# A change to a kernel

A Trainium2 kernel in raw Bass. Each change is traced through the code before it is run; then its result is given, and at the end why.

## The inputs

From the reference program:

~~~python
D_MODEL = 1024
BATCH = 1
SEQ = 512
DEPTH = 1
DEC_BATCH = 8
DEC_SEQ = 4
PAST_LEN = 2048
PAGE_SIZE = 128
HEAD_DIM = 64
N_Q_HEADS = 16
N_KV_HEADS = 2
GQA_GROUP = N_Q_HEADS // N_KV_HEADS
WINDOW = 128
ROPE_THETA = 10000.0
POOL_WIDTH = D_MODEL
POOL_WINDOWS = (2, 4, 8, 16)
N_POOL_GROUPS = len(POOL_WINDOWS)
POOL_GROUP_WIDTH = POOL_WIDTH // N_POOL_GROUPS
POOL_STATE_LEN = max(POOL_WINDOWS) - 1
N_EXPERT_GROUPS = 4
EXPERTS_PER_GROUP = 8
N_EXPERTS = N_EXPERT_GROUPS * EXPERTS_PER_GROUP
TOP_K_INNER = 2
D_EXPERT = 512
MOE_BLOCK = 128
RMS_EPS = 1e-6
Q_W = N_Q_HEADS * HEAD_DIM
KV_W = N_KV_HEADS * HEAD_DIM
OFF_K = Q_W
OFF_V = OFF_K + KV_W
OFF_U = OFF_V + KV_W
OFF_GA = OFF_U + POOL_WIDTH
OFF_GP = OFF_GA + D_MODEL
IN_W = OFF_GP + D_MODEL
kernel_name = 'hybrid_swa_sink_pool_hmoe_step'
_drawn_inputs = setup_inputs
def setup_inputs(seed: int = 0) -> dict:
    key = jax.random.key(seed)
    ks = jax.random.split(key, 24)
    L = DEPTH
    C = POOL_GROUP_WIDTH
    nrm = lambda k, shape, scale: jax.random.normal(k, shape, jnp.float32) * scale
    return {
        'x_prompt': nrm(ks[0], (BATCH, SEQ, D_MODEL), 1.0),
        'x_sample': nrm(ks[1], (DEC_BATCH, DEC_SEQ, D_MODEL), 1.0),
        'cache_k': nrm(ks[2], (L, DEC_BATCH, WINDOW, N_KV_HEADS, HEAD_DIM), 1.0),
        'cache_v': nrm(ks[3], (L, DEC_BATCH, WINDOW, N_KV_HEADS, HEAD_DIM), 1.0),
        'state_pool': nrm(ks[4], (L, DEC_BATCH, POOL_STATE_LEN, POOL_WIDTH), 1.0),
        'norm_mix_g': 1.0 + nrm(ks[5], (L, D_MODEL), 0.05),
        'w_in': nrm(ks[6], (L, D_MODEL, IN_W), D_MODEL ** -0.5),
        'q_norm_g': 1.0 + nrm(ks[7], (L, HEAD_DIM), 0.05),
        'k_norm_g': 1.0 + nrm(ks[8], (L, HEAD_DIM), 0.05),
        'attn_sinks': nrm(ks[9], (L, N_Q_HEADS), 1.0),
        'w_attn_branch': nrm(ks[10], (L, Q_W, D_MODEL), Q_W ** -0.5),
        'pool_mix_w': nrm(ks[11], (L, N_POOL_GROUPS, C, C), C ** -0.5),
        'pool_scale': 1.0 + nrm(ks[12], (L, POOL_WIDTH), 0.1),
        'w_pool_branch': nrm(ks[13], (L, POOL_WIDTH, D_MODEL), POOL_WIDTH ** -0.5),
        'w_out': nrm(ks[14], (L, D_MODEL, D_MODEL), D_MODEL ** -0.5),
        'norm_ffn_g': 1.0 + nrm(ks[15], (L, D_MODEL), 0.05),
        'w_route_group': nrm(ks[16], (L, D_MODEL, N_EXPERT_GROUPS), D_MODEL ** -0.5),
        'b_route_group': nrm(ks[17], (L, N_EXPERT_GROUPS), 0.01),
        'w_route_expert': nrm(ks[18], (L, D_MODEL, N_EXPERTS), D_MODEL ** -0.5),
        'b_route_expert': nrm(ks[19], (L, N_EXPERTS), 0.01),
        'w_expert_gate': nrm(ks[20], (L, N_EXPERTS, D_MODEL, D_EXPERT), D_MODEL ** -0.5),
        'w_expert_up': nrm(ks[21], (L, N_EXPERTS, D_MODEL, D_EXPERT), D_MODEL ** -0.5),
        'w_expert_down': nrm(ks[22], (L, N_EXPERTS, D_EXPERT, D_MODEL), D_EXPERT ** -0.5),
    }
def setup_inputs(seed=0):
    import zlib
    import numpy as np
    out = dict(_drawn_inputs(seed))
    spreads = {}
    factors = {'q_norm_g': 3.873, 'attn_sinks': 4.606, 'b_route_group': 6.363, 'b_route_expert': 5.149}
    for name, (base, spread) in spreads.items():
        noise = np.random.default_rng([zlib.crc32(name.encode()), seed]).standard_normal(out[name].shape)
        drawn = base * np.exp(spread * noise) if base else spread * noise
        out[name] = __import__('jax').numpy.asarray(drawn.astype(out[name].dtype))
    for name, factor in factors.items():
        out[name] = (out[name] * factor).astype(out[name].dtype)
    return out
~~~

## The kernel

This version passes the check below. Parts that the changes do not touch are left out, as marked.

~~~python
from contextlib import ExitStack
import numpy as np
import concourse.bass as bass
from concourse import mybir
ALU = mybir.AluOpType
ACT = mybir.ActivationFunctionType
AX_X = mybir.AxisListType.X
F32 = mybir.dt.float32
BF16 = mybir.dt.bfloat16
U32 = mybir.dt.uint32
I32 = mybir.dt.int32
P = 128
D = 1024
KD = D // P
SEQ = 512
DEC_B, DEC_S = 8, 4
DEC = DEC_B * DEC_S
T = SEQ + DEC
NT = 5
ROWS = [P, P, P, P, DEC]
# ... lines 21 to 23 left out
NKV, NI = 2, 8
# ... lines 25 to 31 left out
NE = NG * EG
DE = 512
JX, JH = D // P, DE // P
C = 64
ROWS_SORTED = 2 * T
NOV = (ROWS_SORTED - 1) // C
# ... lines 38 to 43 stand in the diff
ORDER = [4, 0, 1, 2, 3]
UP = 16
USEG = UP + DEC_S
UW = UP + SEQ + DEC_B * USEG
CONST = {}
_at = 0
for _name, _n in (("ident", 128), ("cos", NT * 32), ("sin", NT * 32), ("dec_mask", 4 * 160),
# ... lines 51 to 56 left out
def constants():
# ... lines 58 to 63 left out
    for row in range(P):
        bb, s = row // 64, row % DEC_S
# ... lines 66 to 93 left out
def above(eng, sem, value):
    if isinstance(value, int) and value <= 0:
        return
    eng.wait_ge(sem, value)
def build(nc, a, o):
    with ExitStack() as ctx:
        def sb(name, shape, dt=F32):
            return ctx.enter_context(nc.sbuf_tensor(name, shape, dt))
        def sem(name):
            return ctx.enter_context(nc.semaphore(name))
# ... lines 104 to 114 left out
        r_bias = sb("r_bias", [P, NG + NE])
        stat = sb("stat", [P, 3, NT])
# ... lines 117 to 123 stand in the diff
                return v
            names = "abcd"[:len(shape)]
            return v.rearrange(f"p ({' '.join(names)}) -> p {' '.join(names)}", **dict(zip(names, shape)))
        def area(at, *shape):
            n = int(np.prod(shape))
            assert at + n <= ARENA
            return split(arena[:, at:at + n], shape)
        hT = area(0, KD, T)
        kT = area(48768, T)
        win_sum = [area(49312 + s * UW, UW) for s in range(2)]
        hU = area(7616, KD, T)
        mixedT = area(7616, KD, T)
        pooledT = area(15232, KD, T)
        gp = merged = pooledT
        qT = area(19584, KD, T)
        attnT = qT
        uT = area(27200, KD, UW)
# ... lines 141 to 160 left out
        ones_f = area(14400, P)
# ... lines 162 to 172 left out
        x_dec = const[:, CONST["cos"][0]:CONST["cos"][0] + D]
        SPLITS = 44160
        split_rows = split(area(SPLITS, 3 * 3 * D // 2).bitcast(BF16), (3, 3, D))
        split_dec = area(SPLITS + 3 * 3 * D // 2, D // 2).bitcast(BF16)
        last_rows = area(49280, D)
# ... lines 178 to 183 left out
        dec_x2T = area(51328, KD, DEC)
        SCRATCH, SCRATCH_END = 52352, 52608
# ... lines 186 to 191 stand in the diff
        y_rows = [area(50304, D)[64 * s:64 * s + C, :] for s in range(2)]
        xT = [area(13888 + s * 512, JX, C) for s in range(2)]
# ... lines 194 to 208 left out
        list_i = sb("list_i", [C, NE], U32)
# ... lines 210 to 214 left out
        ps = ctx.enter_context(nc.psum_tensor("ps", [P, 8, 512], F32))
# ... lines 216 to 221 stand in the diff
        g_in = sem("g_in")
# ... lines 223 to 229 stand in the diff
        kv_rest = sem("kv_rest")
# ... lines 231 to 248 left out
        c11_taken = sem("c11_taken")
# ... lines 250 to 254 left out
        c22_taken = sem("c22_taken")
# ... lines 256 to 262 stand in the diff
        dve_own = sem("dve_own")
        ssq_ready = sem("ssq_ready")
# ... lines 265 to 309 left out
        dec_written = sem("dec_written")
        half_moved = [sem(f"half_moved{b}") for b in range(4)]
        last_written = sem("last_written")
        item_ready = sem("item_ready")
        chunk_in = [sem(f"chunk_in{s}") for s in range(N_CHUNK)]
        last_up = [sem(f"last_up{j}") for j in range(JX // 2)]
# ... lines 316 to 318 left out
        lower_ready = sem("lower_ready")
# ... lines 320 to 325 stand in the diff
        ga_used = sem("ga_used")
# ... lines 327 to 345 left out
        def kind(n):
# ... lines 347 to 389 left out
        def take_probsT(eng, copy, k):
            eng.wait_ge(pT_ready, k + 1)
            above(eng, o_ready, turns[k][0])
            copy(probsT[k % 4], ps[:, 4 - 4 * (k % 2), :]).then_inc(pT_taken[k % 2], 1)
# ... lines 394 to 415 left out
        LAST = 2 * NT - 2
        def x_half(h):
            return last_rows[:, h // LAST * 512:(h // LAST + 1) * 512] if h % 4 == 0 else x_halves[(h - 1) % 4]
        def half_cols(v, h):
            j, c = half_of(h)
            t = ORDER[j]
            return v[t * P:(t + 1) * P, c * 512:(c + 1) * 512]
        SPLIT_HALVES = [h for h in range(LAST) if h == 0 or h % 4]
        def high_words(v):
            return v.bitcast(BF16).rearrange("p (n two) -> p two n", two=2)[:, 1, :]
        def split_parts(h):
            j, c = half_of(h)
            if h == 0:
                own = slice(0, DEC)
                return [(x_dec[own, cols], rest[DEC * n:DEC * (n + 1), :], split_dec[own, cols], split_dec[DEC:2 * DEC, cols],
# ... lines 431 to 436 stand in the diff
        def up_no(e, h):
# ... lines 438 to 443 left out
        def w_up(n):
            return area(CHUNK_AT[n % N_CHUNK], JX // 2, 2, DE)
        def w_down(n):
            return area(CHUNK_AT[n % N_CHUNK], JH, D)
        PIECES = 4
# ... lines 449 to 452 left out
        def piece(n, q):
            rows = area(CHUNK_AT[n % N_CHUNK], PIECES, 4096 // PIECES)[:, q]
            part, e = chunk_of[n]
            if part < 2:
                return rows, a["w_gu"][expert_at(e), part][:, q].rearrange("p u n -> p (u n)")
# ... lines 458 to 466 stand in the diff
            def k_major(v):
# ... lines 468 to 484 left out
            sp.dma_start(x_first[3], a["x"][3 * P:SEQ, :]).then_inc(x_in[3], 16)
            for q in range(4):
                sp.dma_start(x_first[4][DEC * q:DEC * (q + 1), :], a["x"][SEQ:, :]).then_inc(x_in[4], 16)
# ... lines 488 to 500 left out
            sp.dma_start(uT[:, :, UP + SEQ:], a["state_T"]).then_inc(state_in, 16)
# ... lines 502 to 524 left out
            sp.dma_start(x_dec[0:DEC, :], a["x"][SEQ:, :]).then_inc(x_dec_in, 16)
            for h in range(1, 5):
                sp.dma_start(x_half(h), half_cols(a["x"], h)).then_inc(half_in[h - 1], 16)
            sp.dma_start(x_half(LAST), half_cols(a["x"], LAST)).then_inc(last_half_in, 16)
            def load_chunk(n):
                part, e = chunk_of[n]
                if part < 2:
                    sp.dma_start(w_up(n), a["w_gu"][expert_at(e), part]).then_inc(chunk_in[n % N_CHUNK], 16)
# ... lines 533 to 538 left out
            sp.wait_ge(out_ready, half_no(NT - 1, 0) + 1)
            load_chunk(EARLY)
# ... lines 541 to 546 stand in the diff
                part, e = chunk_of[n - N_CHUNK]
                if in_pieces(n):
                    for q in range(PIECES):
                        if q < PIECES - 1:
                            sp.wait_ge(first_pieces, part * (PIECES - 1) + q + 1)
                        else:
                            sp.wait_ge((ga_used, gu_ready)[part], 1)
                        rows, source = piece(n, q)
                        sp.dma_start(rows, source).then_inc(chunk_in[n % N_CHUNK], 16)
                    continue
                sp.wait_ge((ga_used, gu_ready, dn_ready)[part], e + 1)
                if n == up_no(NE - 1, 1):
                    for j in range(JX // 2):
# ... lines 560 to 568 left out
            with sp.If(n_item > 0):
                with sp.Fori(0, n_item) as i:
                    expert = sp.value_load(item_i[0:1, bass.ds(i, 1)], min_val=0, max_val=NE - 1)
                    for h in range(2):
                        sp.dma_start(w_up(h), a["w_gu"][bass.ds(expert, 1), h].squeeze(0)).then_inc(chunk_in[h], 16)
                    sp.dma_start(w_down(2), a["w_ed"][bass.ds(expert, 1)].squeeze(0)).then_inc(chunk_in[2], 16)
# ... lines 575 to 577 left out
                sp.wait_ge(y_out[s], 16 * (NE // 2))
        @block.gpsimd
# ... lines 580 to 591 stand in the diff
            pool.dma_start(o["us"], a["state"][:, DEC_S:, :]).then_inc(nu_out, 16)
            pool.wait_ge(rot_ready, NT)
# ... lines 594 to 596 left out
            pool.dma_start(o["ks"][:, WIN - DEC_S:, :], k_rows[0:DEC, 4, :]).then_inc(kv_out, 16)
            pool.dma_start(o["vs"][:, WIN - DEC_S:, :], v_rows[0:DEC, 4, :]).then_inc(kv_out, 16)
            pool.wait_ge(ssq_ready, NT)
            pool.memset(uT[:, :, 0:UP], 0.0).then_inc(zeros_set, 1)
            pool.wait_ge(c12_act, 4)
# ... lines 602 to 617 stand in the diff
                    pool.wait_ge(rest_ready, h)
                    pool.dma_start(x_half(h + 3), half_cols(a["x"], h + 3)).then_inc(half_moved[h - 2], 16)
            def add_y(index, s):
                pool.indirect_dma_start(
# ... lines 622 to 633 stand in the diff
                add_y(list_i[:, e:e + 1], e % 2)
            pool.wait_ge(item_ready, 1)
# ... lines 636 to 648 left out
        def _(act):
            def copy(out, in_):
                return act.activation(out, in_, ACT.Copy)
            act.wait_ge(zeros_set, 1)
# ... lines 653 to 660 left out
            for n in range(3 * NT):
                u, t = n // NT, tile_of[n]
                r, s, bank = ROWS[t], n % 2, 4 + n % 4
# ... lines 664 to 668 left out
                above(act, rot_ready, n - 1)
                parts = 1 if t < NT - 1 else 2 if u == 0 else 4
                m = w // parts
                for q in range(parts):
                    ins = act.activation(z_sq[s][0:r, q * m:(q + 1) * m], ps[q * r:(q + 1) * r, bank, 0:m], ACT.Square,
                                         scale=stat[q * r:(q + 1) * r, 2, t:t + 1])
                ins.then_inc(z_sq_ready, 1)
# ... lines 676 to 682 stand in the diff
                                       scale=stat[rows, 2, t:t + 1])
                for q in range(parts):
                    ins = act.activation(z_raw[s][0:r, q * m:(q + 1) * m], ps[q * r:(q + 1) * r, bank, 0:m], ACT.Copy,
# ... lines 686 to 690 left out
            def keep_p1(n):
                act.wait_ge(prod_ready, done[(n, "1")])
                above(act, c21_taken, min(n - 1, 12))
                above(act, unit_merged, n - 1 - 12)
                copy(kept[n % 2][0], ps[:, banks(n)[0], 0:HALF]).then_inc(p1_kept, 1)
            def keep_u2(n):
                act.wait_ge(prod_ready, done[(n, "6")])
                copy(kept[n % 2][1], ps[:, banks(n)[0], 0:HALF]).then_inc(u2_kept, 1)
            def keep_u4(n):
# ... lines 700 to 702 left out
                copy(kept[n % 2][0], ps[:, banks(n)[0], 0:HALF]).then_inc(u4_kept, 1)
            def take_c12(n):
                m, bank = tiles_of(n)[0], banks(n)[0]
                act.wait_ge(prod_ready, done[(n, "3")])
                if kind(n) == U:
# ... lines 708 to 710 left out
                    copy(split(uT[:, m, UP + SEQ:], (DEC_B, USEG))[:, :, UP:],
                         split(ps[:, bank, SEQ - HALF:HALF], (DEC_B, DEC_S))).then_inc(c12_act, 1)
# ... lines 713 to 720 left out
                copy(out, ps[:, bank, 0:HALF]).then_inc(c12_act, 1)
# ... lines 722 to 744 left out
            def take_heads(i):
                act.wait_ge(o_ready, i + 1)
                if i == DECODE:
                    out = attnT[:, :, SEQ:].rearrange("p i (b s) -> p b i s", s=DEC_S)
                    copy(out, split(ps[:, 5, 0:256], (DEC_B, NI, DEC_S))).then_inc(o_taken, 1)
                    return
                b, g = group(i)[0:2]
                copy(attnT[:, 4 * g:4 * g + 4, b * P:(b + 1) * P], split(ps[:, 5, :], (4, P))).then_inc(o_taken, 1)
# ... lines 753 to 800 left out
            def gate_a(m):
                act.wait_ge(c12_act, 8)
                act.wait_ge(c21_taken, 8)
                act.activation(uT[:, m, 0:T], uT[:, m, 0:T], ACT.Sigmoid).then_inc(sig_ga, 1)
# ... lines 805 to 839 left out
            def take_turned(h):
                act.wait_ge(turned, h + 1)
                above(act, logit_ready, h - 1)
                if h == 0:
                    copy(dec_x2T, split(ps[:, 4, 0:KD * DEC], (KD, DEC))).then_inc(x2T_taken, 1)
                    return
                copy(x2T[(h - 1) % 2], split(ps[:, 4, :], (4, P))).then_inc(x2T_taken, 1)
# ... lines 847 to 870 left out
            def take_hidT(e, s):
                act.wait_ge(hidT_ready, e + 1)
                copy(hidT[s], split(ps[:, 4, s * JH * C:(s + 1) * JH * C], (JH, C))).then_inc(hidT_taken, 1)
            def do_silu(e, s, scale):
                act.wait_ge(gu_ready, e + 1)
                if isinstance(e, int) and e == 0:
# ... lines 877 to 880 left out
            def take_y(e, s, turn):
                act.wait_ge(dn_ready, e + 1)
# ... lines 883 to 898 stand in the diff
                s = e % 2
                take_hidT(e - 1, 1 - s)
                if e == NE - 1:
# ... lines 902 to 908 stand in the diff
            act.wait_ge(item_ready, 1)
            n_item = act.value_load(n_item_i[0:1, 0:1], min_val=0, max_val=NOV)
# ... lines 911 to 917 stand in the diff
        @block.vector
        def _(dve):
            own = [0]
            def link(ins):
                own[0] += 1
                ins.then_inc(dve_own, 1)
                dve.wait_ge(dve_own, own[0])
# ... lines 925 to 964 left out
                dve.tensor_copy(before_bf, cc("before"))
# ... lines 966 to 1055 left out
            def take_c11(n):
# ... lines 1057 to 1060 left out
                if kind(n) == U:
                    tt(uT[:, m, UP:UP + HALF], y, p1, ALU.add).then_inc(c11_taken, 1)
                elif kind(n) == GA:
                    dve.wait_ge(nu_out, 16 * 3)
                    dve.wait_ge(pooled_ready, m + 2)
                    tt(uT[:, m, 0:HALF], y, p1, ALU.add).then_inc(c11_taken, 1)
# ... lines 1067 to 1081 left out
            def take_c22(n):
# ... lines 1083 to 1086 left out
                if kind(n) == U:
# ... lines 1088 to 1090 left out
                    tt(split(uT[:, m, UP + SEQ:], (DEC_B, USEG))[:, :, UP:], split(xx[:, SEQ - HALF:], (DEC_B, DEC_S)),
                       split(y[:, SEQ - HALF:], (DEC_B, DEC_S)), ALU.add).then_inc(c22_taken, 1)
                elif kind(n) == GA:
                    tt(uT[:, m, HALF:T], xx, y, ALU.add).then_inc(c22_taken, 1)
# ... lines 1095 to 1100 left out
            def take_c12(n):
                m, bank, p1 = tiles_of(n)[0], banks(n)[0], kept[n % 2][0]
# ... lines 1103 to 1109 left out
                tt(p1, uT[:, m, HALF:T], value, ALU.mult).then_inc(c12_dve, 1)
                dve.wait_ge(c12_dve, n - 11)
                tt(merged[:, m, HALF:], gp[:, m, HALF:], p1, ALU.add)
            def take_c21(n):
# ... lines 1114 to 1117 left out
                if kind(n) == U:
                    tt(uT[:, m, UP:UP + HALF], y, u2, ALU.add).then_inc(c21_taken, 1)
                elif kind(n) == GA:
                    tt(uT[:, m, 0:HALF], y, u2, ALU.add).then_inc(c21_taken, 1)
# ... lines 1122 to 1127 left out
            def pool_block(m):
# ... lines 1129 to 1148 left out
                tt(out[:, 0:16], out[:, 0:16], u[:, UP:UP + 16], ALU.subtract).then_inc(pooled_ready, 1)
# ... lines 1150 to 1167 left out
            def normalise(i, v):
# ... lines 1169 to 1175 left out
                s, w, cols = (i + 1) % 2, group(i)[2], slice(4 * v, 4 * v + 4)
# ... lines 1177 to 1187 left out
            dve.wait_ge(z_ready, 3 * NT)
# ... lines 1189 to 1195 stand in the diff
                    ts(mixedT[:, m, HALF:], ps[:, 7, 0:HALF], p_scale[:, m:m + 1], None, ALU.mult).then_inc(mix_taken[1], 1)
            for i in range(N_GROUP):
# ... lines 1198 to 1201 left out
                if n is None:
# ... lines 1203 to 1208 left out
                if n is None:
# ... lines 1210 to 1253 left out
            def add_out(j, c):
# ... lines 1255 to 1257 left out
                if h == 0:
                    dve.wait_ge(x_dec_in, 16)
                    for q, cols in enumerate(slice(at, at + D // 4) for at in range(0, D, D // 4)):
                        ins = tt(x_dec[0:r, cols], ps[DEC * q:DEC * (q + 1), 0, 0:D // 4], x_dec[0:r, cols], ALU.add)
                else:
                    if h < 5:
                        dve.wait_ge(half_in[h - 1], 16)
# ... lines 1265 to 1271 stand in the diff
                k = SPLIT_HALVES.index(h)
                dve.wait_ge(x2_ready, h + 1)
                above(dve, parts_taken, k)
# ... lines 1275 to 1281 left out
            def half_mean(j):
# ... lines 1283 to 1285 left out
                ts(half_ms[0:r, t:t + 1], ssq[0:r, 0, t:t + 1], 1.0 / D, EPS, ALU.mult, ALU.add).then_inc(half_ms_ready, 1)
# ... lines 1287 to 1332 left out
            def first_hots(j):
                out = hot[:, :, j, :] if j < NT - 1 else hot_last
                tt(out, across(cc("place"), 2), over(mark[:, j, 0:2], C), ALU.is_equal).then_inc(hot_ready, 1)
            def one_hots(s, marks):
# ... lines 1337 to 1344 stand in the diff
                r = ROWS[t]
# ... lines 1346 to 1349 left out
                if j == 0:
                    for n in range(1, 3):
                        ins = dve.tensor_copy(mark[n * DEC:(n + 1) * DEC, 0, :], mark[0:DEC, 0, :])
# ... lines 1353 to 1401 left out
            def take_x(e, s):
                dve.wait_ge(xe_ready, e + 1)
                tt(xT[s], split(ps[:, x_bank(s), :], (JX, C)), over(g_ffn[:], C), ALU.mult).then_inc(xe_taken, 1)
# ... lines 1405 to 1408 left out
            def take_y(e, s, turn):
                dve.wait_ge(dn_ready, e + 1)
                above(dve, y_out[s], 16 * turn)
                dve.sem_inc(passed, 1)
                dve.tensor_copy(y_rows[s][0:C, 0:512], ps[0:C, 6 + s, :]).then_inc(y_taken[0], 1)
            def column(table, e):
# ... lines 1415 to 1422 stand in the diff
                if not last:
                    take_x(e + 1, 1 - s)
                if not last and (not isinstance(e, int) or e > 0):
# ... lines 1426 to 1445 left out
            def last_items():
# ... lines 1447 to 1461 left out
                link(tt(item[:, 1, :], item[:, 1, :], steps, ALU.mult))
# ... lines 1463 to 1469 stand in the diff
            dve.wait_ge(gexp_ready, 1)
# ... lines 1471 to 1476 left out
            link(tt(w_second, w_first, e_exp, ALU.mult))
# ... lines 1478 to 1485 stand in the diff
            dve.wait_ge(weights_listed, 1)
# ... lines 1487 to 1491 left out
            base_written(dve)
# ... lines 1493 to 1542 left out
        def _(pe):
            mm, transpose = pe.matmul, pe.transpose
            def rotT(n):
# ... lines 1546 to 1551 left out
                if u == 0:
                    transpose(ps[:, n % 2, 0:r], k_rows[0:r, t, :], ident[0:r, 0:r]).then_inc(rotT_ready, 1)
# ... lines 1554 to 1563 left out
            for n in range(3 * NT):
                u, t = n // NT, tile_of[n]
                r, w, bank = ROWS[t], (256 if u == 0 else 512), 4 + n % 4
# ... lines 1567 to 1572 left out
                above(pe, z_taken, n - 3)
                if t == NT - 1:
                    ins = quarters_product(bank, hU, slot(u, KD, w), w // 4)
                else:
                    for k in range(KD):
# ... lines 1578 to 1580 left out
                        ins = mm(ps[0:r, bank, 0:w], hU[:, k, t * P:t * P + r], slot(u, KD, w)[:, k, :],
# ... lines 1582 to 1584 left out
                    rotT(n - 2)
                if n % NT == NT - 1:
# ... lines 1587 to 1593 stand in the diff
                        ins = mm(ps[:, 2 + j // 4, (j % 4) * P:(j % 4) * P + m], ones_f[0:m, :], r_diag[0:m, j * P:j * P + m],
                                 start=True, stop=True)
# ... lines 1596 to 1598 left out
            def product(n, q):
                (x_bank, y_bank), e, last = banks(n), entry(n), before_it(n)
                left, right = FACTORS[q]
                if q == "1":
# ... lines 1603 to 1612 left out
                    elif kind(last) < POOL:
                        pe.wait_ge(c12_act, last + 1)
                    else:
                        pe.wait_ge(c12_dve, last - 11)
                    if n == 16:
                        pe.wait_ge(o_taken, N_GROUP)
                elif q == "2":
                    if n == 0:
                        pe.wait_ge(z_taken, 3 * NT)
                    elif last is not None:
                        pe.wait_ge(c21_taken, last + 1)
                elif q == "6":
                    pe.wait_ge(p1_kept, n + 1)
                    pe.wait_ge(sums_ready, 4 * n + 4)
                    pe.wait_ge(tsum_ready, (4, 4, 4, 8, 12)[kind(n)])
# ... lines 1628 to 1656 left out
            def scores(i):
# ... lines 1658 to 1660 left out
                if i == DECODE:
                    pe.wait_ge(cache_in, 32)
                    pe.wait_ge(own_keys, 1)
                    for v in range(NKV):
                        rows = slice(64 * v, 64 * v + 64)
# ... lines 1666 to 1673 left out
                for j in range(4):
                    for v in range(NKV):
                        rows = slice(64 * v, 64 * v + 64)
# ... lines 1677 to 1679 left out
            def probsT_turn(k):
# ... lines 1681 to 1686 left out
                for j in range(4):
                    if i == DECODE:
                        rows = d_probs[:, 2 * kb + j // 2, (j % 2) * P:(j % 2 + 1) * P]
                    else:
                        rows = split(probs[(i + 1) % 2][:, 0:8 * w], (NKV, 4, w))[:, v, j, kb * P:(kb + 1) * P]
                    ins = transpose(ps[:, 4 - 4 * (k % 2), j * P:(j + 1) * P], rows, ident)
                ins.then_inc(pT_ready, 1)
            def mixed_values(i):
                above(pe, o_taken, i)
                if i == DECODE:
                    for g in range(4):
# ... lines 1698 to 1700 left out
                        for v in range(NKV):
                            rows = slice(64 * v, 64 * v + 64)
# ... lines 1703 to 1711 left out
                for kb in range(len(tiles)):
                    for v in range(NKV):
                        k, rows = first_turn[i] + v * len(tiles) + kb, slice(64 * v, 64 * v + 64)
# ... lines 1715 to 1783 left out
            def turn(h):
# ... lines 1785 to 1793 left out
            def route(h):
# ... lines 1795 to 1807 left out
                for k in ks:
                    rows = dec_x2T[:, k, :] if h == 0 else x2T[(h - 1) % 2][:, k % 4, :]
# ... lines 1810 to 1846 left out
            def select(s, js, bank=0):
                for j in js:
                    t = ORDER[j]
                    for j, n in SELECT[j]:
                        r = 3 * DEC if j == 0 else P
                        rows = split_dec if j == 0 else split_rows[:, t, n, :] if j < NT - 1 else last_rows
                        places = hot[:, s, j, :] if j < NT - 1 else hot_last[:, s, :]
                        for c in range(2):
# ... lines 1855 to 1863 stand in the diff
            route(2 * NT - 2)
            tile_list(NT - 2)
            pe.wait_ge(hot_ready, NT - 1)
            pe.wait_ge(parts_taken, len(SPLIT_HALVES))
            pe.wait_ge(lower_ready, len(SPLIT_HALVES))
            pe.wait_ge(ssq2_ready, LAST + 1)
# ... lines 1870 to 1872 left out
            pe.wait_ge(hot_ready, NT)
            select(0, (NT - 1,)).then_inc(picked, 1)
# ... lines 1875 to 1881 left out
                ins.then_inc(list_ready, 1)
# ... lines 1883 to 1894 stand in the diff
                    pieces = h == 1 and isinstance(e, int) and e == NE - 1
# ... lines 1896 to 1898 left out
                    for jj in range(JX // 2):
                        if pieces:
                            pe.wait_ge(last_up[jj], 16)
                        j = h * (JX // 2) + jj
                        mm(ps[0:C, 2 + s, :], xT[s][:, j, :], w[:, jj, 1, :], start=j == 0, stop=j == JX - 1)
                        ins = mm(ps[64:64 + C, 2 + s, :], xT[s][:, j, :], w[:, jj, 0, :], start=j == 0, stop=j == JX - 1)
                        if isinstance(e, int) and e == 0 and jj < PIECES - 1:
                            ins.then_inc(first_pieces, 1)
                    ins.then_inc(used, 1)
            def turn_hid(e, s):
                before_transposing(hid_ready, e + 1)
                rows, own = split(hid, (JH, P)), slice(0, C)
                for j in range(JH):
                    ins = transpose(ps[:, 4, (s * JH + j) * C:(s * JH + j + 1) * C], rows[:, j, :], ident[own, own])
                ins.then_inc(hidT_ready, 1)
            def down(e, s, n, more, between=None):
                pieces = isinstance(e, int) and e == NE - 1
# ... lines 1916 to 1918 left out
                for q in range(2):
# ... lines 1920 to 1943 stand in the diff
            ins.then_inc(count_ready, 1)
            down(0, 0, down_no(0), 0, 2)
            for e in range(2, NE):
                s = e % 2
                turn_hid(e - 1, 1 - s)
                if e == NE - 1:
# ... lines 1950 to 1956 stand in the diff
            filled = -(-3 * NE // N_CHUNK)
# ... lines 1958 to 1960 left out
            with pe.If(n_item > 0):
# ... lines 1962 to 1969 stand in the diff
def kernel(x_prompt, x_sample, cache_k, cache_v, state_pool, norm_mix_g, w_in, q_norm_g, k_norm_g, attn_sinks,
# ... lines 1971 to 1976 left out
    by_column = [w_cols[:, :, U_OFF:GA_OFF], w_cols[:, :, GA_OFF:GP_OFF], w_cols[:, :, GP_OFF:],
                 f(w_pool_branch)[0].reshape(KD, P, D).transpose(1, 0, 2),
                 f(w_attn_branch)[0].reshape(NKV, NI, HD, D).transpose(0, 2, 1, 3).reshape(P, KD, D)]
    arrays = {
        "x": np.concatenate([f(x_prompt).reshape(SEQ, D), f(x_sample).reshape(DEC, D)]),
        "cache_k": f(cache_k).reshape(DEC_B, WIN, P), "cache_v": f(cache_v).reshape(DEC_B, WIN, P),
        "cache_kT": f(cache_k).reshape(DEC_B, WIN, P).transpose(2, 0, 1),
        "state": f(state_pool).reshape(DEC_B, PAST_U, D),
        "state_T": np.pad(f(state_pool).reshape(DEC_B, PAST_U, KD, P).transpose(3, 2, 0, 1),
# ... lines 1986 to 1998 left out
        "w_gu": np.stack([f(w_expert_up)[0].reshape(NE, 2, JX // 2, P, DE), f(w_expert_gate)[0].reshape(NE, 2, JX // 2, P, DE)],
                         axis=4).transpose(0, 1, 3, 2, 4, 5),
# ... lines 2001 to 2022 left out
~~~

## The check

Each version is built for the chip and then run in the instruction-level simulator with its race detector on. The run must end, and the outputs must be finite and agree with the reference within bounds. A version can fail by a data race, a semaphore race, a deadlock, NaN or inf, wrong values, a read of memory that it has not written, or a refusal by the build. The simulator fills memory that was never written with NaN and refuses most reads of bytes that still belong to an earlier tile. The race detector takes semaphore waits and drains, with what follows from them, as order. Queue order serves between TensorE's matmuls and transposes, except in the row-tile case below; on another engine it does not order a compute instruction's write after an earlier compute instruction's read, whatever the distance. It also counts as data races, when nothing orders them, two engines on one PSUM bank and 32-partition quadrant, reads included; two matmuls from different row tiles of one tiling mode into one bank and quadrant; and two Pool instructions in which different Q7 cores both read or both write the same 16 partitions, the cores being counted from each operand's start partition. A wait on an engine's compute instruction covers its earlier compute instructions. Most reads of SBUF or PSUM bytes last written under another tensor's name are refused, padding included.

## Change 1, to the kernel above

~~~diff
--- before.py
+++ after.py
@@ -38,6 +38,7 @@
 NOBODY = 1024
 N_CHUNK = 10
 BIAS = 4096
+GATHERED = range(2, 9)
 UNROLL = 10
 MASKED = -1.0e30
 NEVER = -3.0e38
@@ -117,7 +118,7 @@
         z_stat = sb("z_stat", [P, 2, 3, 8])
         a_stat = sb("a_stat", [P, 2, 4, 8])
         d_stat = sb("d_stat", [P, 4, 4])
-        ARENA = 53152
+        ARENA = 54016
         arena = sb("arena", [P, ARENA])
         def split(v, shape):
             if len(shape) == 1:
@@ -186,6 +187,7 @@
         hot = split(area(52608, 2 * (NT - 1) * C // 2).bitcast(BF16), (2, NT - 1, C))
         hot_last = area(52864, 2, C)
         mark_tmp = area(52992, NT, NE)
+        x_rows = [area(52992, D)[64 * s:64 * s + C, :] for s in range(2)]
         CHUNK_AT = [8192] + [19584 + 4096 * c for c in range(6)] + [0, 4096, 15488]
         EARLY = 7
         x_picked = [area(51328 + 512 * s, 512) for s in range(2)]
@@ -216,6 +218,7 @@
         def cc(name, *shape):
             at, n = CONST[name]
             return split(const[:, at:at + n], shape or (n,))
+        x2_rows = nc.dram_tensor("x2_rows", (T, D), F32, kind="Internal").ap()
         ident = cc("ident")
         before_bf, ones_bf = (cbf[:, n * P:(n + 1) * P] for n in range(2))
         ident_in = sem("ident_in")
@@ -223,7 +226,6 @@
         xT_in = [sem(f"xT_in{t}") for t in range(NT)]
         xT_rest = sem("xT_rest")
         hT_first = sem("hT_first")
-        ones_set = sem("ones_set")
         rstd_ready = sem("rstd_ready")
         diag_ready = sem("diag_ready")
         rb_ready = sem("rb_ready")
@@ -256,7 +258,6 @@
         unit_merged = sem("unit_merged")
         sig_ga = sem("sig_ga")
         sig_gp = sem("sig_gp")
-        u_dec_copied = sem("u_dec_copied")
         w_used = sem("w_used")
         zeros_set = sem("zeros_set")
         act_own = sem("act_own")
@@ -320,6 +321,7 @@
         hot_ready = sem("hot_ready")
         picked = sem("picked")
         x_staged = sem("x_staged")
+        x_full = [sem(f"x_full{s}") for s in range(2)]
         item_own = sem("item_own")
         xe_ready = sem("xe_ready")
         xe_taken = sem("xe_taken")
@@ -431,6 +433,10 @@
                          split_dec[2 * DEC:3 * DEC, cols]) for n, cols in enumerate((slice(0, 512), slice(512, D)))]
             upper, middle, lower = (split_rows[:, ORDER[j], n, c * 512:(c + 1) * 512] for n in range(3))
             return [(x_half(h), rest, upper, middle, lower)]
+        SELECTED = [e for e in range(NE) if e not in GATHERED]
+        N_SELECTED = len(SELECTED)
+        def turn_of(e):
+            return SELECTED.index(e) if isinstance(e, int) else e - len(GATHERED)
         SELECT = [[(0, 0)]] + [[(j, n) for n in range(3)] for j in range(1, NT - 1)] + [[(NT - 1, 0)]]
         def x_bank(s):
             return (1, 5)[s]
@@ -458,9 +464,9 @@
             return rows, a["w_ed"][expert_at(e)][:, q]
         def base_written(eng):
             for b in range(4):
-                eng.wait_ge(half_moved[b], 48 if b < 3 else 16)
-            eng.wait_ge(last_written, 16)
-            eng.wait_ge(dec_written, 16)
+                eng.wait_ge(half_moved[b], 80 if b < 3 else 32)
+            eng.wait_ge(last_written, 32)
+            eng.wait_ge(dec_written, 32)
         block = ctx.enter_context(nc.Block())
         @block.sync
         def _(sp):
@@ -541,6 +547,7 @@
             sp.wait_ge(out_ready, LAST + 1)
             load_chunk(EARLY + 1)
             sp.wait_ge(x2_ready, LAST + 1)
+            sp.dma_start(half_cols(x2_rows, LAST), x_half(LAST)).then_inc(last_written, 16)
             sp.dma_start(half_cols(o["y"], LAST), x_half(LAST)).then_inc(last_written, 16)
             load_chunk(N_CHUNK - 1)
             for n in range(N_CHUNK, 3 * NE):
@@ -580,12 +587,11 @@
         def _(pool):
             pool.memset(eps[:], EPS).then_inc(zeros_set, 1)
             pool.wait_ge(zeros_set, 1)
-            pool.memset(ones_f, 1.0).then_inc(ones_set, 1)
-            pool.wait_ge(ones_set, 1)
+            pool.memset(ones_f, 1.0).then_inc(zeros_set, 1)
             for q in range(1, 4):
-                pool.wait_ge(zeros_set, q)
+                pool.wait_ge(zeros_set, q + 1)
                 pool.memset(v_rows[32 * q:32 * q + 32, 4, :], 0.0).then_inc(zeros_set, 1)
-            pool.wait_ge(zeros_set, 4)
+            pool.wait_ge(zeros_set, 5)
             pool.wait_ge(z_ready, NT)
             pool.dma_start(o["ks"][:, 0:WIN - DEC_S, :], a["cache_k"][:, DEC_S:, :]).then_inc(kv_out, 16)
             pool.dma_start(o["vs"][:, 0:WIN - DEC_S, :], a["cache_v"][:, DEC_S:, :]).then_inc(kv_out, 16)
@@ -602,16 +608,19 @@
             pool.wait_ge(c21_taken, 4)
             pool.dma_start(o["up_T"], uT[:, :, UP + SEQ - UP:UP + SEQ]).then_inc(nu_out, 16)
             pool.tensor_copy(split(u_decT.rearrange("p k n -> p (k n)"), (KD, DEC_B, DEC_S)),
-                             uT[:, :, UP + SEQ:].rearrange("p k (b u) -> p k b u", b=DEC_B)[:, :, :, UP:]).then_inc(u_dec_copied, 1)
-            pool.wait_ge(u_dec_copied, 1)
+                             uT[:, :, UP + SEQ:].rearrange("p k (b u) -> p k b u", b=DEC_B)[:, :, :, UP:]).then_inc(zeros_set, 1)
+            pool.wait_ge(zeros_set, 7)
             pool.dma_start(o["us_T"], u_decT).then_inc(nu_out, 16)
+            pool.memset(area(52992, D), 0.0).then_inc(zeros_set, 1)
             pool.wait_ge(x2_ready, 1)
+            pool.dma_start(x2_rows[SEQ:, :], x_dec[0:DEC, :]).then_inc(dec_written, 16)
             pool.dma_start(o["y"][SEQ:, :], x_dec[0:DEC, :]).then_inc(dec_written, 16)
             for h in range(1, LAST):
                 pool.wait_ge(x2_ready, h + 1)
+                pool.dma_start(half_cols(x2_rows, h), x_half(h)).then_inc(half_moved[(h - 1) % 4], 16)
                 pool.dma_start(half_cols(o["y"], h), x_half(h)).then_inc(half_moved[(h - 1) % 4], 16)
                 if 1 < h < 5:
-                    pool.wait_ge(half_moved[h - 2], 16)
+                    pool.wait_ge(half_moved[h - 2], 32)
                     pool.wait_ge(turned, h)
                     pool.wait_ge(ssq2_ready, h)
                     pool.wait_ge(parts_taken, h)
@@ -622,12 +631,20 @@
                     out=o["y"], out_offset=bass.IndirectOffsetOnAxis(ap=index, axis=0),
                     in_=y_rows[s][0:C, :], in_offset=None, compute_op=ALU.add,
                     bounds_check=T - 1, oob_is_err=False).then_inc(y_out[s], 16)
-            pool.wait_ge(dec_written, 16)
-            for bb in range(4):
-                pool.wait_ge(half_moved[bb], 48 if bb < 3 else 16)
-            pool.wait_ge(last_written, 16)
+            def gather_x(e):
+                pool.indirect_dma_start(
+                    out=x_rows[e % 2][0:C, :], out_offset=None, in_=x2_rows,
+                    in_offset=bass.IndirectOffsetOnAxis(ap=list_i[:, e:e + 1], axis=0),
+                    bounds_check=T - 1, oob_is_err=False).then_inc(x_full[e % 2], 16)
+            base_written(pool)
             pool.wait_ge(rows_listed, 1)
+            pool.wait_ge(zeros_set, 8)
+            for e in GATHERED[0:2]:
+                gather_x(e)
             for e in range(NE):
+                if e + 4 in GATHERED[2:]:
+                    pool.wait_ge(xe_ready, e + 3)
+                    gather_x(e + 4)
                 for q in range(2):
                     pool.wait_ge(y_taken[q], e + 1)
                 above(pool, y_out[(e + 1) % 2], 16 * ((e + 1) // 2))
@@ -676,7 +693,7 @@
                 if u == 0 and t < NT - 1:
                     act.activation(v_rows[:, t, :], ps[:, bank, P:2 * P], ACT.Copy, scale=stat[:, 2, t:t + 1])
                 elif u == 0:
-                    act.wait_ge(zeros_set, 4)
+                    act.wait_ge(zeros_set, 5)
                     for v in range(NKV):
                         rows = slice(64 + 32 * v, 96 + 32 * v)
                         act.activation(v_rows[0:r, t, HD * v:HD * (v + 1)], ps[rows, bank, 0:HD], ACT.Copy,
@@ -883,16 +900,20 @@
                 above(act, y_out[s], 16 * turn)
                 act.sem_inc(passed, 1)
                 copy(y_rows[s][0:C, 512:1024], ps[64:64 + C, 6 + s, :]).then_inc(y_taken[1], 1)
-            def stage_x(e, s, bank=0):
-                act.wait_ge(picked, e + 1)
-                above(act, xe_ready, e - 1)
-                copy(x_picked[s], ps[:, bank, :]).then_inc(x_staged, 1)
+            def stage_x(turn, free, bank=0, s=None):
+                act.wait_ge(picked, turn + 1)
+                above(act, xe_ready, free)
+                copy(x_picked[turn % 2 if s is None else s], ps[:, bank, :]).then_inc(x_staged, 1)
+            def stage(e):
+                turn = SELECTED.index(e)
+                stage_x(turn, SELECTED[turn - 2] + 1)
             stage_x(0, 0)
-            stage_x(1, 1, 3)
+            stage_x(1, 0, 3)
             do_silu(0, 0, root_of(0))
             take_hidT(0, 0)
             do_silu(1, 1, root_of(1))
-            stage_x(2, 0)
+            if 2 in SELECTED:
+                stage(2)
             base_written(act)
             take_y(0, 0, 0)
             for e in range(2, NE):
@@ -902,7 +923,8 @@
                     take_y(e - 1, 1 - s, (e - 1) // 2)
                 do_silu(e, s, root_of(e))
                 if e + 1 < NE:
-                    stage_x(e + 1, 1 - s)
+                    if e + 1 in SELECTED:
+                        stage(e + 1)
                     take_y(e - 1, 1 - s, (e - 1) // 2)
             take_hidT(NE - 1, 1)
             take_y(NE - 1, 1, NE // 2 - 1)
@@ -911,7 +933,7 @@
             with act.If(n_item > 0):
                 with act.Fori(0, n_item) as i:
                     act.wait_ge(rows_listed, i + 2)
-                    stage_x(i + NE, 0)
+                    stage_x(i + N_SELECTED, i + NE, s=0)
                     do_silu(i + NE, 0, item_list_w[0:C, 1:2])
                     take_hidT(i + NE, 0)
                     take_y(i + NE, 0, i + NE // 2)
@@ -1189,7 +1211,7 @@
             dve.wait_ge(rotT_taken, NT)
             dve.tensor_copy(kcT[:, :, P:], kT[:, SEQ:].unsqueeze(1).to_broadcast((P, DEC_B, DEC))).then_inc(own_keys, 1)
             dve.wait_ge(state_in, 16)
-            dve.wait_ge(zeros_set, 5)
+            dve.wait_ge(zeros_set, 6)
             def take_mixes(*ms):
                 for m in ms:
                     dve.wait_ge(mix_ready, 2 * m + 2)
@@ -1265,7 +1287,7 @@
                     elif h == LAST:
                         dve.wait_ge(last_half_in, 16)
                     else:
-                        dve.wait_ge(half_moved[(h - 1) % 4], 32)
+                        dve.wait_ge(half_moved[(h - 1) % 4], 48)
                     ins = tt(x_half(h), ps[:, out_bank(h), :], x_half(h), ALU.add)
                 ins.then_inc(x2_ready, 1)
             def split_half(h):
@@ -1337,8 +1359,8 @@
                 tt(hot[:, s], across(cc("place"), NT - 1), marks[:, 0:NT - 1].to_broadcast((P, NT - 1, C)), ALU.is_equal)
                 tt(hot_last[:, s:s + 1, :], across(cc("place"), 1), marks[:, NT - 1:].to_broadcast((P, 1, C)), ALU.is_equal)\
                     .then_inc(hot_ready, 1)
-            def hot_places(e, s):
-                dve.wait_ge(picked, e - 1)
+            def hot_places(e, turn, s):
+                dve.wait_ge(picked, turn - 1)
                 one_hots(s, mark[:, :, e:e + 1] if isinstance(e, int) else mark[:, :, bass.ds(e, 1)])
             def hits(j):
                 t = ORDER[j]
@@ -1415,8 +1437,8 @@
                 return table[0:C, 0, e:e + 1] if isinstance(e, int) else table[0:C, 0, bass.ds(e, 1)]
             def step(e, k, half, last=False):
                 s = k % 2
-                if not last and (not isinstance(e, int) or e > 1):
-                    hot_places(e + 1, 1 - s)
+                if not last and (not isinstance(e, int) or e + 1 in SELECTED):
+                    hot_places(e + 1, turn_of(e + 1), (k + 1 - len(GATHERED)) % 2 if not isinstance(e, int) else turn_of(e + 1) % 2)
                 if last:
                     take_y(e - 1, 1 - s, half - (1 - s))
                 hidden(e, s, column(list_w, e))
@@ -1463,7 +1485,7 @@
                 link(dve.tensor_copy(item_i[:], item[:, 0, :]))
                 link(dve.tensor_reduce(total, more, AX_X, ALU.add))
                 dve.tensor_copy(n_item_i[:], total).then_inc(item_ready, 1)
-            dve.wait_ge(half_moved[0], 48)
+            dve.wait_ge(half_moved[0], 80)
             take_x(0, 0)
             dve.wait_ge(list_ready, 1)
             ts(list_i[:], ps[0:C, 5, 0:NE], float(NOBODY), None, ALU.add).then_inc(rows_listed, 1)
@@ -1478,8 +1500,9 @@
             for c, w in enumerate((w_first, w_second)):
                 ins = tt(pick[:, c, :, 1, :], pick[:, c, :, 1, :], over(w, NE), ALU.mult)
             ins.then_inc(hit_ready, 1)
-            hot_places(2, 0)
-            dve.wait_ge(half_moved[1], 48)
+            if 2 in SELECTED:
+                hot_places(2, 2, 0)
+            dve.wait_ge(half_moved[1], 80)
             take_x(1, 1)
             dve.wait_ge(list_ready, 2)
             dve.tensor_copy(list_w[:], split(ps[0:C, 4, 0:2 * NE], (2, NE))).then_inc(weights_listed, 1)
@@ -1587,7 +1610,7 @@
                     pe.wait_ge(z_ready, n + 1)
                     pe.sem_inc(w_used, 1)
                 if n == NT + 1:
-                    pe.wait_ge(ones_set, 1)
+                    pe.wait_ge(zeros_set, 2)
                     pe.wait_ge(diag_ready, 1)
                     for j in range(NT):
                         m = ROWS[j]
@@ -1855,9 +1878,9 @@
                             ins = mm(ps[64 * c:64 * c + C, bank, :], places[0:r], rows[0:r, c * 512:(c + 1) * 512],
                                      start=j == 0, stop=j == NT - 1)
                 return ins
-            def select_rows(e, s):
-                pe.wait_ge(hot_ready, e + NT - 1)
-                pe.wait_ge(x_staged, e)
+            def select_rows(turn, s):
+                pe.wait_ge(hot_ready, turn + NT - 1)
+                pe.wait_ge(x_staged, turn)
                 select(s, range(NT)).then_inc(picked, 1)
             turn(2 * NT - 2)
             tile_ranks(NT - 2)
@@ -1883,12 +1906,22 @@
             def before_transposing(sem, value):
                 pe.wait_ge(sem, value)
                 pe.sem_inc(passed, 1)
-            def turn_x(e, s):
-                before_transposing(x_staged, e + 1)
-                rows = x_picked[s]
+            def turn_x(s, turn, part):
+                before_transposing(x_staged, turn + 1)
                 for j in range(JX // 2):
-                    ins = transpose(split(ps[:, x_bank(s), :], (2, JX // 2, C))[:, :, j, :], rows[:, j * P:(j + 1) * P], ident)
+                    ins = transpose(split(ps[:, x_bank(s), :], (2, JX // 2, C))[:, :, j, :], x_picked[part][:, j * P:(j + 1) * P], ident)
                 ins.then_inc(xe_ready, 1)
+            def turn_gathered(e, s):
+                pe.wait_ge(x_full[s], 16 * ((e - GATHERED[0]) // 2 + 1))
+                rows, own = split(x_rows[s], (JX, P)), slice(64 * s, 64 * s + C)
+                for j in range(JX):
+                    ins = transpose(ps[:, x_bank(s), j * C:(j + 1) * C], rows[:, j, :], ident[own, own])
+                ins.then_inc(xe_ready, 1)
+            def turn_rows(e):
+                if e in GATHERED:
+                    turn_gathered(e, e % 2)
+                else:
+                    turn_x(e % 2, SELECTED.index(e), SELECTED.index(e) % 2)
             def gate_up(e, s, n, more):
                 pe.wait_ge(xe_taken, e + 1)
                 for h, used in enumerate((ga_used, gu_ready)):
@@ -1920,24 +1953,25 @@
                     above(pe, y_taken[q], e - 1)
                 for j in range(JH):
                     if between is not None and j == JH // 2:
-                        turn_x(between, between % 2)
+                        turn_rows(between)
                     if pieces:
                         pe.wait_ge(last_down[j], 16)
                     for q in range(2):
                         ins = mm(ps[64 * q:64 * q + C, 6 + s, :], hidT[s][:, j, :], w_down(n)[:, j, 512 * q:512 * q + 512],
                                  start=j == 0, stop=j == JH - 1)
                 ins.then_inc(dn_ready, 1)
-            turn_x(0, 0)
+            turn_rows(0)
             select(1, (NT - 1,), 3).then_inc(picked, 1)
             tile_list(NT - 1)
             gate_up(0, 0, up_no(0, 0), (0, 0))
             pe.wait_ge(rows_listed, 1)
-            turn_x(1, 1)
+            turn_rows(1)
             pe.wait_ge(hit_ready, NT + 1)
             list_rows(ps[0:C, 4, 0:2 * NE], 1, 2)
             gate_up(1, 1, up_no(1, 0), (0, 0))
             turn_hid(0, 0)
-            select_rows(2, 0)
+            if 2 in SELECTED:
+                select_rows(2, 0)
             for t in range(NT):
                 r = ROWS[t]
                 ins = mm(ps[:, 7, 256:256 + NE], ones_bf[0:r, :], one_hot_bf[0:r, t, :], start=t == 0, stop=t == NT - 1)
@@ -1950,7 +1984,8 @@
                     down(e - 1, 1 - s, down_no(e - 1), 0)
                 gate_up(e, s, up_no(e, 0), (0, 0))
                 if e < NE - 1:
-                    select_rows(e + 1, 1 - s)
+                    if e + 1 in SELECTED:
+                        select_rows(SELECTED.index(e + 1), SELECTED.index(e + 1) % 2)
                     down(e - 1, 1 - s, down_no(e - 1), 0, e + 1)
             turn_hid(NE - 1, 1)
             down(NE - 1, 1, down_no(NE - 1), 0)
@@ -1962,8 +1997,8 @@
                 with pe.Fori(0, n_item) as i:
                     pe.wait_ge(hit_ready, i + (NT + 2))
                     list_rows(ps[0:C, 0, 0:3 * NE], 0, 3)
-                    select_rows(i + NE, 0)
-                    turn_x(i + NE, 0)
+                    select_rows(i + N_SELECTED, 0)
+                    turn_x(0, i + N_SELECTED, 0)
                     gate_up(i + NE, 0, 0, [i * 16 + 16 * (filled + PIECES - 1)] * 2)
                     turn_hid(i + NE, 0)
                     down(i + NE, 0, 2, i * 16 + 16 * filled)
~~~

### Trace

1. The diff in order.
 - `GATHERED` is 2..8.
 - `ARENA` goes from 53152 to 54016 words.
 - `x_rows` is two 64-partition halves of area 52992..54016.
 - `x2_rows` is an internal DRAM tensor of T rows.
 - `ones_set` and `u_dec_copied` go; `x_full[0..1]` come.
 - `SELECTED` and `turn_of` are new.
 - `base_written` waits for 80/80/80/32, 32 and 32. SP stores the last half twice.
 - Pool: all memsets count on `zeros_set`, a new memset clears `area(52992, D)`, stores are doubled, and `gather_x` is added.
 - ScalarE: `zeros_set` 5, and `stage_x` by turn.
 - VectorE: `zeros_set` 6, `half_moved` 48 and 80, `hot_places` by turn.
 - PE: `zeros_set` 2, `select_rows` by turn, `turn_gathered`, `turn_rows`.

2. Space. `x_rows` ends at 52992+1024 = 54016, exactly `ARENA`. Growth is 864 words, 3456 bytes per partition. Most other allocations are left out, so no total can be formed and no refusal can be claimed.

3. `zeros_set`. eps gives 1 and ones_f gives 2. The loop waits for 2, 3, 4 and gives 3, 4, 5. The uT memset gives 6, the `u_decT` copy 7, the new memset 8. PE needs ones_f and waits for 2; ScalarE needs the v_rows zeros and waits for 5; VectorE needs the uT zeros and waits for 6. One engine makes every increment in order. The counts hold.

4. `half_moved`. Halves 1..7 fall on b = 0,1,2,3,0,1,2. For b = 0: two stores at h=1 give 32, the reload at h=2 (after `wait_ge(half_moved[h - 2], 32)`) gives 48, and two stores at h=5 give 80. VectorE's wait before h=5 is 48. For b = 3 only h=4 stores, giving 32. `last_written` and `dec_written` get 32 each. The constants match. Waits on these semaphores in omitted lines cannot be checked.

5. Is every row of `x2_rows` written before a gather reads it? Row 512 on comes from `x_dec`, halves 1..7 from Pool, half 8 from SP. `base_written(pool)` needs the full count of each, so all have landed. The index column is ready by `rows_listed` 1.

6. Gather counts. Experts 2 and 3 are gathered first. In the loop, e=0..4 gathers 4..8 after `xe_ready >= e+3`, which is the transpose of expert e+2, the previous user of that half. PE waits on x_full: e=2:16, 3:16, 4:32, 5:32, 6:48, 7:48, 8:64. The increments on s=0 are 16, 32, 48, 64, and on s=1 they are 16, 32, 48. Only one gather per semaphore is in flight.

7. Does Pool's new wait close a cycle? At e=2 it wants `xe_ready` 5, which comes inside `down(2, ..., 4)`. That needs x_full[0] = 32, issued at e=0, plus y_taken 1 and hidT of 2. ScalarE reaches hidT of 2 after `take_y(1, ...)`, which needs no y_out. At e=4, `down(4)` needs y of 2 taken, hence y_out[0] = 16 from expert 0, already issued. No cycle.

8. Out-of-range indices. Empty list places hold 1024, above T-1, so the row is not written. It holds zero or an older row. Without the memset these would be unwritten bytes; `pool.wait_ge(zeros_set, 8)` precedes the gather.

9. `turn_gathered`. Input is 64 partitions at 0 or 64, `ident[own, own]` starts on the same partition, and outputs are columns j*64 of bank 1 or 5. `take_x` reads `(JX, C)`, the same order. The bank was released by `xe_taken` of e-2, awaited in `gate_up`. s=0 uses bank 1 and s=1 uses bank 5, so these two row tiles do not share a bank.

10. Turns. SELECTED is 0, 1, 9..31, so N_SELECTED = 25. For e+1=9, turn 2, slot 0: `hot_places` waits for picked 1, `select_rows(2)` waits for hot_ready 6 (5 from the first hots, 1 new) and x_staged 2, and `stage(9)` waits for picked 3 and xe_ready 1. For 20, turn 13, slot 1 in all three engines. For 31, turn 24, slot 0, hot_ready 28. `turn_of` for a dynamic e is e-7, which agrees for e≥9. Whether every dynamic step has e≥8 stands in left-out lines.

11. Items. The first item is turn 25: hot_ready 29, picked 26. x_picked[0] was last used by expert 31, and the new free value i+32 covers that. hot slot 0 was last read by turn 24; VectorE's hidden step for 31 needs gu_ready 32, a later PE instruction. Could `step(0)` newly place hots for expert 1? It would also repeat `take_x(1, 1)`, so step cannot start at 0.

12. The new memset's bytes. `mark_tmp = area(52992, NT, NE)` covers 52992..53152, inside `x_rows`. Pool now writes these bytes on all 128 partitions: `pool.memset(area(52992, D), 0.0).then_inc(zeros_set, 1)`. Its increment is value 8. Who waits for 8? Only `pool.wait_ge(zeros_set, 8)`, after `rows_listed`. VectorE's highest printed `zeros_set` wait is 6; PE's is 2 and ScalarE's 5.

13. Could another signal carry the memset to VectorE before the marks are computed? After it Pool issues only DMAs, with no wait on 8 between. The Trainium skill's PSUM page says the sequencer waits only for earlier instructions to be dispatched, not completed, so a DMA issued behind a memset does not prove it finished. `half_moved` therefore reports the stores and reloads, not the memset. The marks feed `first_hots` before `rows_listed`; for the first tile, the printed VectorE waits are on SP loads.

14. The mark code is left out, so the exact access to `mark_tmp` is unprinted; its name and shape, and `ARENA` ending at its last word, show that it is used. In time the memset runs well before, but no semaphore orders the two writes. The other direction, any mark reads before the gather's write, would close on `rows_listed`.

15. Weighing. Counts, turns, gathers and layouts agree. The one open pair is the Pool memset against VectorE's scratch in 52992..53152: a write-write pair between engines without a wait. The forecast is a data race there. The doubt lies in the unprinted mark lines, and in whether a DMA's completion also covers Pool's earlier memset.

Verdict before the run: it fails with a data race (chance of passing: 42 in 100).

### Result

The version passed the check.

## Why change 1 passed

A near version failed with a data race:

~~~text
RaceCondition: Single-core race (core 0)
READ(arena) without proper synchronization with prior op WRITE(arena) which is Pool instruction #17, but this READ is only synchronized with Pool instructions through #9.
Prior Instruction I-426 :  PL Memset wait:S[ssq_ready]>=5 out=[dt.float32@arena_set+27200:[[54016, 128], [688, 8], [1, 16]]] mode=Const constant=0  update:S[zeros_set]++1
Current Instruction I-2297 : DVE TensorTensor wait:S[c11_taken]>=1 out=[dt.float32@arena_set+49313:[[54016, 128], [1, 687]]] in=[dt.float32@arena_set+27201:[[54016, 128], [1, 687]], dt.float32@arena_set+27200:[[54016, 128], [1, 687]]] op=AluOpType.add  update:S[dve_own]++1
~~~

From that version to this one:

~~~diff
--- before.py
+++ after.py
@@ -612,4 +612,5 @@
             pool.wait_ge(zeros_set, 7)
             pool.dma_start(o["us_T"], u_decT).then_inc(nu_out, 16)
+            pool.memset(area(52992, D), 0.0).then_inc(zeros_set, 1)
             pool.wait_ge(x2_ready, 1)
             pool.dma_start(x2_rows[SEQ:, :], x_dec[0:DEC, :]).then_inc(dec_written, 16)
@@ -638,4 +639,5 @@
             base_written(pool)
             pool.wait_ge(rows_listed, 1)
+            pool.wait_ge(zeros_set, 8)
             for e in GATHERED[0:2]:
                 gather_x(e)
@@ -1210,5 +1212,5 @@
             dve.tensor_copy(kcT[:, :, P:], kT[:, SEQ:].unsqueeze(1).to_broadcast((P, DEC_B, DEC))).then_inc(own_keys, 1)
             dve.wait_ge(state_in, 16)
-            dve.wait_ge(zeros_set, 5)
+            dve.wait_ge(zeros_set, 6)
             def take_mixes(*ms):
                 for m in ms:
~~~

The easiest place to break was the merged count. `ones_set` is gone and `pool.memset(ones_f, 1.0)` now increments `zeros_set`, so every later Pool value rises by one: eps 1, ones_f 2, the three v_rows memsets 3 to 5, the uT memset 6. `dve.wait_ge(zeros_set, 6)` keeps VectorE behind `pool.memset(uT[:, :, 0:UP], 0.0)`.

The near version kept 5, which the last v_rows memset already meets. Its message names this pair: I-426 writes from arena word 27200, the start of uT, and I-2297 reads 27200 and 27201 while synchronized with Pool only through #9, likely that last v_rows memset. In the kernel before the change the same 5 was right, because ones_f counted on `ones_set` and the uT memset brought the value to 5.

The near version also lacked the `x_rows` memset and `pool.wait_ge(zeros_set, 8)`. These give a value to rows whose index 1024 fails `bounds_check=T - 1`. A run without only those two lines is not shown. The deciding rule comes from the code's counts: a wait must reach the value its own producer gives.

The trace in hindsight. Steps 13 to 15 went wrong; the facts in step 12, the overlap and the printed `zeros_set` waits, are true. Step 13 held that later signals report "the stores and reloads, not the memset". The stated check says that a wait on an engine's compute instruction covers its earlier compute instructions; `half_moved` counts only DMAs. But Pool waits with `pool.wait_ge(zeros_set, 8)` before it issues the gathers, PE's `turn_gathered` waits for their `x_full`, and VectorE's `take_x` waits for the `xe_ready` that follows, so in the checker these waits order mark work after them behind the memset. Those lines are printed; the gathers were counted in step 6 and the wait for 8 in step 12.

Step 13 also stretched the PSUM page's passage on a sequencer `nop` to a Pool DMA. That passage says nothing of a DMA's completion; whether it covers an earlier Pool memset on the chip stays unproven. Step 14 then made a race of an access whose place it could not see; the pass shows that the checker found no such unordered pair. The fault named there is not in the passing version by the checker's rules.

Steps 3 and 8 had closed the real risks correctly.

To carry over. When memsets are moved onto a shared semaphore, renumber every waiter in all engines against the value its own producer now gives. Before calling an added Pool write unordered, list the waiter's later waits on compute instructions that follow it on Pool, and on anything that Pool issues after its own wait for it, since this checker counts them as covering it.
